# A change to a kernel

A Trainium2 kernel in raw Bass. Each change is traced through the code before it is run; then its result is given, and at the end why.

## The inputs

From the reference program:

~~~python
D_MODEL = 1024
BATCH = 1
SEQ = 1024
DEPTH = 1
N_MEM = 256
EPS = 1e-6
NEG_INF = -1e30
Q_BLOCK = 128
MLA_HEADS = 8
MLA_NOPE = 64
MLA_ROPE = 32
MLA_V = 64
MLA_Q_RANK = 256
MLA_KV_RANK = 128
ROPE_THETA = 10000.0
NSA_HEADS = 8
NSA_KV_GROUPS = 2
NSA_HD = 64
CMP_LEN = 32
CMP_STRIDE = 16
CMP_HIDDEN = 128
SLC_LEN = 64
SLC_TOPK = 16
WIN = 512
FORCE_SCORE = 1e9
REL_BUCKETS = 32
REL_MAX_EXACT = 16
REL_MAX_DIST = 512
MEM_HEADS = 4
MEM_HD = 64
N_EXPERTS = 32
TOP_K = 4
D_FF = 1024
SWIGLU_LIMIT = 7.0
SWIGLU_ALPHA = 1.702
MOE_BLOCK = 128
D_MIX = MLA_HEADS * MLA_V + NSA_HEADS * NSA_HD
IN_SPLIT_SIZES = (MLA_Q_RANK, MLA_KV_RANK, MLA_ROPE, NSA_HEADS * NSA_HD) + (NSA_KV_GROUPS * NSA_HD,) * 6 + (3 * NSA_HEADS,)
IN_COLS = sum(IN_SPLIT_SIZES)
kernel_name = "hymba_mla_nsa_t5bias_memxattn_gptoss_moe"
~~~

The reference program's inputs, by name, type and shape:

~~~text
x: float32 [1, 1024, 1024]
mem: float32 [1, 256, 1024]
g_attn_norm: float32 [1, 1024]
w_in: float32 [1, 1024, 1720]
g_cq: float32 [1, 256]
w_uq: float32 [1, 256, 768]
g_ckv: float32 [1, 128]
w_ukv: float32 [1, 128, 1024]
g_q_mla: float32 [1, 96]
g_k_mla: float32 [1, 96]
cmp_k_pos: float32 [1, 32, 64]
cmp_k_w1: float32 [1, 32, 64, 128]
cmp_k_w2: float32 [1, 128, 64]
cmp_v_pos: float32 [1, 32, 64]
cmp_v_w1: float32 [1, 32, 64, 128]
cmp_v_w2: float32 [1, 128, 64]
g_q_nsa: float32 [1, 64]
g_k_nsa: float32 [1, 64]
rel_table: float32 [32, 8]
g_out_mla: float32 [1, 512]
g_out_nsa: float32 [1, 512]
w_out: float32 [1, 1024, 1024]
g_mem_norm: float32 [1, 1024]
g_mem_src: float32 [1, 1024]
w_mq: float32 [1, 1024, 256]
w_mkv: float32 [1, 1024, 512]
g_mq: float32 [1, 64]
g_mk: float32 [1, 64]
w_mo: float32 [1, 256, 1024]
g_moe_norm: float32 [1, 1024]
router_w: float32 [1, 1024, 32]
router_b: float32 [1, 32]
w_gate_up: float32 [1, 32, 1024, 2048]
b_gate_up: float32 [1, 32, 2048]
w_down: float32 [1, 32, 1024, 1024]
b_down: float32 [1, 32, 1024]
~~~

## The kernel

This version passes the check below. Parts that the changes do not touch are left out, as marked.

~~~python
from contextlib import ExitStack
import numpy as np
import concourse.bass as bass
from concourse import mybir
F32 = mybir.dt.float32
U32 = mybir.dt.uint32
I32 = mybir.dt.int32
ALU = mybir.AluOpType
ACT = mybir.ActivationFunctionType
AX = mybir.AxisListType
P = 128
D = 1024
S = 1024
NT = S // P
KD = D // P
EPS = 1e-6
NEG = -1e30
HM, NOPE, ROPE, VD = 8, 64, 32, 64
QK = NOPE + ROPE
QR, KVR = 256, 128
HN, G, HD = 8, 2, 64
# ... lines 22 to 26 left out
N_MEM, MH, MHD = 256, 4, 64
NE, TOPK, FF = 32, 4, 1024
LIMIT, ALPHA = 7.0, 1.702
# ... lines 30 to 34 left out
PASS = 256
NPASS = NE + (S * TOPK - NE) // PASS
NOBODY = 1 << 20
CAP = S
CREDIT = 16
# ... lines 40 to 43 left out
    def __init__(self, eng, sem, turn=0, per=0):
        self.eng, self.sem, self.base, self.per, self.n = eng, sem, turn * per, per, 0
# ... lines 46 to 51 left out
def bcast(ap, shape):
    return ap.to_broadcast(shape)
def hold(eng, sem):
    eng.sem_inc(sem)
# ... lines 56 to 58 left out
    e.sb = lambda n, s, d=F32: ctx.enter_context(nc.sbuf_tensor(n, s, d))
    e.sems, e.plain_sems = [], []
    def sem(name):
        e.sems.append(nc.alloc_semaphore(name=name))
        return e.sems[-1]
# ... lines 64 to 71 left out
    e.sem = sem
    e.ps = ctx.enter_context(nc.psum_tensor("ps" + str(nc.next_id()), [P, 8, 512], F32))
# ... lines 74 to 76 left out
        sb, sem, ps = add_tools(nc, e, ctx)
# ... lines 78 to 82 left out
        s_in, s_tab, s_rows, s_rowsum = sem("u_in"), sem("u_table"), sem("u_rows"), sem("u_row_done")
        s_out = sem("u_rev_stored")
# ... lines 85 to 118 left out
        sb, sem, ps = add_tools(nc, e, ctx)
# ... lines 120 to 124 left out
        ident = sb("ident_a", [P, P])
# ... lines 126 to 396 left out
def stage_compress(nc, e):
    with ExitStack() as ctx:
        sb, sem, ps = add_tools(nc, e, ctx)
        ident = sb("ident_c", [P, P])
# ... lines 401 to 414 left out
        s_in, s_ps, s_dv, s_act, s_out = (sem("c_" + n) for n in ("in", "pe", "dve", "act", "stored"))
        with nc.Block() as block:
# ... lines 417 to 465 left out
            def _(dve):
                n = [0]
                def step(ins):
                    ins.then_inc(s_dv, 1)
                    n[0] += 1
                    dve.wait_ge(s_dv, CREDIT + n[0])
# ... lines 472 to 491 left out
def stage_attend(nc, e):
# ... lines 493 to 507 left out
    with ExitStack() as ctx:
        sb, sem, ps = add_tools(nc, e, ctx)
        plain = e.dma_sem
        ident = sb("ident_t", [P, P])
# ... lines 512 to 528 left out
        s_s, s_m, s_p, s_o, s_y, s_dch = (plain("t_" + n) for n in ("scores", "max", "probs", "out", "y", "dve_chain"))
# ... lines 530 to 549 left out
        with nc.Block() as block:
            @block.gpsimd
            def _(pool):
                pool.memset(sc[:, :, :, :], 0.0).then_inc(s_set, 1)
            @block.sync
            def _(sp):
# ... lines 556 to 563 left out
                def load_nsa(hp):
                    k, g = hp % 2, hp // 2
                    sp.dma_start(qn[:, k, :], e.d_qn_flat[2 * hp:2 * hp + 2].rearrange("h d n -> (h d) n")).then_inc(s_ln[k], 16)
                    for h in range(2):
                        half = slice(h * HD, (h + 1) * HD)
# ... lines 569 to 600 left out
            def _(pe):
                def scores(u):
# ... lines 603 to 609 left out
                    for piece, c0, w in pieces(u):
                        if piece >= 2:
                            pe.wait_ge(s_m, 2 * (piece - 1))
                        for h in range(2):
                            half = slice(h * HD, (h + 1) * HD)
                            out = ps[:, 2 * (piece % 2) + h, 0:w]
                            cols = slice(lo + c0, lo + c0 + w)
                            rows = slice(q * P, (q + 1) * P)
# ... lines 618 to 624 left out
                def turn(u, g):
# ... lines 626 to 633 left out
                def values(u):
# ... lines 635 to 641 left out
                    for n, t in enumerate(ts):
                        for h in range(2):
                            out = ps[h * VD:(h + 1) * VD, 6 + u % 2, 0:P]
                            cols = slice(n * P, (n + 1) * P)
# ... lines 646 to 680 left out
            def _(act):
# ... lines 682 to 708 left out
            def _(dve):
                n = [0]
                def step(ins):
                    ins.then_inc(s_dch, 1)
                    n[0] += 1
                    dve.wait_ge(s_dch, n[0])
# ... lines 715 to 773 left out
def stage_memory(nc, e):
    with ExitStack() as ctx:
        sb, sem, ps = add_tools(nc, e, ctx)
        MT = N_MEM // P
        ident = sb("ident_m", [P, P])
# ... lines 779 to 784 left out
        kk = sb("kk", [P, MH, MHD])
        none = sb("none", [P, 2 * NE * CAP // P], U32)
        s_in, s_pe, s_act, s_dv, s_z, s_k = (sem("m_" + n) for n in ("in", "pe", "act", "dve", "rows_unused", "key"))
        with nc.Block() as block:
            @block.sync
            def _(sp):
# ... lines 791 to 799 left out
            def _(pool):
# ... lines 801 to 803 left out
            def _(act):
# ... lines 805 to 813 left out
            def _(dve):
                n = [0]
                def step(ins):
                    ins.then_inc(s_dv, 1)
                    n[0] += 1
                    dve.wait_ge(s_dv, CREDIT + n[0])
# ... lines 820 to 844 left out
            def _(pe):
# ... lines 846 to 859 left out
def stage_mix(nc, e):
    with ExitStack() as ctx:
        sb, sem, ps = add_tools(nc, e, ctx)
        NX = NT
        ident, before, ones = sb("ident_x", [P, P]), sb("before", [P, P]), sb("ones", [P, P])
# ... lines 865 to 885 left out
        s_y, s_x = [sem(f"x_y{i}") for i in range(2)], [sem(f"x_x{i}") for i in range(NX)]
        s_h3st = [sem(f"x_h3_stored{i}") for i in range(2)]
        s_sc, s_dv, s_ak = e.dma_sem("x_scattered"), sem("x_dve"), sem("x_act")
# ... lines 889 to 895 left out
        with nc.Block() as block:
            @block.sync
            def _(sp):
# ... lines 899 to 931 left out
            def _(pool):
# ... lines 933 to 943 left out
            def _(act):
                n = [0]
                def step(ins):
                    ins.then_inc(s_ak, 1)
                    n[0] += 1
                    act.wait_ge(s_ak, C + n[0])
# ... lines 950 to 980 left out
            def _(dve):
                n = [0]
                def step(ins):
                    ins.then_inc(s_dv, 1)
                    n[0] += 1
                    dve.wait_ge(s_dv, C + n[0])
                def wait(name, k, per=1):
                    dve.wait_ge(m[name], C + per * (k + 1))
                def halves(ap):
                    return ap.rearrange("p (c n) -> p c n", c=2)
                def turned(dst, src, gain):
                    d4 = dst.rearrange("p (c n) d -> p c n d", c=2)
                    s4 = src.rearrange("p c (n d) -> p c n d", d=P)
                    if gain is None:
                        return dve.tensor_copy(d4, s4)
                    return dve.tensor_tensor(d4, s4, bcast(gain.rearrange("p (c n) -> p c n", c=2).unsqueeze(3), [P, 2, 4, P]), ALU.mult)
# ... lines 997 to 1093 left out
            def _(pe):
                def wait(name, k, per=1):
                    if k is not None and k >= 0:
                        pe.wait_ge(m[name], C + per * (min(k, NT - 1) + 1))
                def turn(src, bank):
# ... lines 1099 to 1106 left out
                for t in range(NT + DEEP - 1):
# ... lines 1108 to 1112 left out
                    if b is not None:
# ... lines 1114 to 1117 left out
                        project(h2T, w_mq, slice(0, MH * MHD), 6).then_inc(m["q"], 1)
                    if d is not None:
                        wait("h3", d)
                        wait("p", t - 2, MH)
                        turn(h3[:, d % 2, :], 4).then_inc(m["h3T"], 1)
# ... lines 1123 to 1129 left out
                    if d is not None:
                        wait("h3Td", d)
                        wait("gmT", d - 1)
                        project(h3T, rw, slice(0, NE), 7).then_inc(m["lg"], 1)
# ... lines 1134 to 1145 left out
                    if a is not None:
                        project(yT, w_out, slice(512, 1024), 3).then_inc(m["o1"], 1)
# ... lines 1148 to 1154 left out
                    if d is not None:
# ... lines 1156 to 1158 left out
                        pe.transpose(ps[0:NE, 7, 2 * NE:2 * NE + P], gm[:, :], ident[:, :]).then_inc(m["rk"], 1)
# ... lines 1160 to 1179 left out
                    if c is not None:
# ... lines 1181 to 1183 left out
                        project(oT, w_mo, slice(512, 1024), 1, n=2).then_inc(m["mo"], 1)
                    if a is not None:
                        wait("h2", a)
                        wait("x3", t - 3)
                        turn(h2[:, :], 2).then_inc(m["h2T"], 1)
def stage_plan(nc, e):
    with ExitStack() as ctx:
# ... lines 1191 to 1198 stand in the diff
            def _(pool):
                give_credit(pool, e.sems)
            @block.sync
# ... lines 1202 to 1209 stand in the diff
            @block.vector
            def _(dve):
                n = [0]
                def step(ins):
                    ins.then_inc(s_dv, 1)
# ... lines 1215 to 1221 stand in the diff
                for k in range(1, CAP // PASS):
                    step(dve.tensor_scalar(a[:, :], cnt[:, :], float(k * PASS), None, ALU.is_gt))
                    step(dve.tensor_tensor(npas[:, :], npas[:, :], a[:, :], ALU.add))
                step(dve.tensor_tensor_scan(ends[:, :], ones[:, :], npas[:, :], 0.0, ALU.mult, ALU.add))
# ... lines 1226 to 1233 left out
                step(dve.tensor_reduce(r[:, 3:4], a[:, :], AX.X, ALU.add))
                step(dve.tensor_tensor(r[:, 6:7], r[:, 3:4], r[:, 2:3], ALU.subtract))
                step(dve.tensor_scalar(r[:, 6:7], r[:, 6:7], 0.0, None, ALU.max))
# ... lines 1237 to 1243 stand in the diff
        NCH = 4
        JD = FF // P
        CF = FF // NCH
        FULL, HALF, QUARTER = P, P // 2, P // 4
        ident = sb("ident_e", [P, P])
        wg = sb("wg", [P, NCH, KD, 512])
        wd = sb("wd", [P, NCH, 2, D])
        src, dst = sb("src", [P, 2, 2], U32), sb("dst", [P, 2, 2], U32)
# ... lines 1252 to 1258 stand in the diff
            ("ident", "source_rows", "target_rows", "rowsT", "rowsT_copied", "rows_set"))
# ... lines 1260 to 1287 stand in the diff
                return
            half = len(sizes) // 2
            with eng.If(n > sizes[half - 1]):
# ... lines 1291 to 1317 stand in the diff
                sp.dma_start(ident[:, :], e.c_ident).then_inc(s_id, 16)
                with sp.Fori(0, NPASS) as i:
                    n = rows_left(sp, i)
                    ex = expert(sp, i)
# ... lines 1322 to 1336 stand in the diff
                sp.wait_ge(s_all, NPASS)
                for t in range(NT):
                    if t >= NCH:
                        sp.wait_ge(s_free, t - NCH + 1)
                    sp.dma_start(wg[:, t % NCH, :, :].rearrange("p a b -> p (a b)"),
                                 e.d_ys[t * P * TOPK:(t + 1) * P * TOPK, :].rearrange("(p k) n -> p (k n)", k=TOPK)).then_inc(s_yr[t % NCH], 16)
            @block.gpsimd
            def _(pool):
                give_credit(pool, e.sems)
                def gather(i):
# ... lines 1347 to 1350 left out
                    for b in range(2):
                        pool.indirect_dma_start(out=xg[:, b, :], out_offset=None, in_=e.d_h3, bounds_check=S - 1, oob_is_err=False,
                                                in_offset=bass.IndirectOffsetOnAxis(ap=src[:, b, 0:1], axis=0)).then_inc(s_x, 16)
# ... lines 1354 to 1356 left out
                with pool.Fori(0, NPASS) as i:
                    n = rows_left(pool, i)
                    with pool.If(n > 0):
# ... lines 1360 to 1362 left out
                        pool.wait_ge(s_y, CREDIT + 2 * i + 2)
                        hold(pool, e.pool_passed)
                        for b in range(2):
                            pool.indirect_dma_start(out=e.d_ys, out_offset=bass.IndirectOffsetOnAxis(ap=dst[:, b, 1:2], axis=0),
                                                    in_=ys[:, b, :], in_offset=None, bounds_check=S * TOPK - 1, oob_is_err=False).then_inc(s_st, 16)
                        pool.wait_ge(s_st, 32 * i + 32)
                        pool.sem_inc(s_sd)
                        pool.sem_inc(s_all)
            @block.scalar
# ... lines 1372 to 1391 stand in the diff
                            act.wait_ge(s_x, 32 * i + 32)
                            hold(act, e.act_passed)
                            sources(i + 1, first_slot(act, i + 1))
                            act.wait_ge(s_sd, CREDIT + i)
                            hold(act, e.act_passed)
# ... lines 1397 to 1416 stand in the diff
                act.wait_ge(s_out, 16 * NT)
            @block.vector
            def _(dve):
                dve.memset(aT[:, :, :], 0.0).then_inc(s_xset, 1)
                dve.memset(ys[:, :, :], 0.0).then_inc(s_xset, 1)
                dve.wait_ge(s_xset, CREDIT + 3)
                with dve.Fori(0, NPASS) as i:
                    n = rows_left(dve, i)
                    with dve.If(n > 0):
# ... lines 1426 to 1446 stand in the diff
                                wait(s_u)
# ... lines 1448 to 1470 stand in the diff
                    for k in range(TOPK):
                        if TOPK * t + k:
                            dve.wait_ge(s_sum, TOPK * t + k)
                        dve.scalar_tensor_tensor(e.x3[:, t, :], yr[:, k, :], e.g4[:, t, k:k + 1], e.x3[:, t, :], ALU.mult, ALU.add).then_inc(s_sum, 1)
                    dve.wait_ge(s_sum, TOPK * t + TOPK)
                    dve.sem_inc(s_free)
            @block.tensor
            def _(pe):
                def turn_rows(i, nb, busy=None):
                    pe.wait_ge(s_x, 32 * i + 32)
# ... lines 1481 to 1573 stand in the diff
        e.d_qm, e.d_km, e.d_vm = d("d_qm", [HM, QK, S]), d("d_km", [HM, QK, S]), d("d_vm", [HM, S, VD])
        e.d_qn_flat = d("d_qn", [HN, HD, S])
        e.d_qn = [e.d_qn_flat[p::2] for p in range(2)]
        e.d_kn, e.d_cn = d("d_kn", [2, G * HD, S]), d("d_cn", [2, G * HD, S])
        e.d_vn = [d("d_vs", [G, S, HD]), d("d_vw", [G, S, HD])]
# ... lines 1579 to 1585 stand in the diff
        stage_setup(nc, e)
        stage_memory(nc, e)
# ... lines 1588 to 1594 left out
def shape_constants():
# ... lines 1596 to 1602 left out
    half = ROPE // 2
# ... lines 1604 to 1606 left out
    return {
# ... lines 1608 to 1616 left out
        "c_post2": f([QK ** -0.5] * HM + [1.0] * HM),
        "c_cvalid": f((np.arange(P) >= CMP_LEN - 1)[:, None]),
# ... lines 1619 to 1624 stand in the diff
    import concourse.bacc as bacc
    from concourse.bass_utils import run_bass_kernel_spmd as run
# ... lines 1627 to 1629 left out
    dram = {name: nc.dram_tensor("in_" + name, a.shape, mybir.dt.from_np(a.dtype), kind="ExternalInput").ap()
# ... lines 1631 to 1633 left out
    e.g_ckv, e.w_ukv, e.g_q_mla, e.g_k_mla, e.cmp_k_pos, e.cmp_k_w1 = (dram[n] for n in 'g_ckv w_ukv g_q_mla g_k_mla cmp_k_pos cmp_k_w1'.split())
    e.cmp_k_w2, e.cmp_v_pos, e.cmp_v_w1, e.cmp_v_w2, e.g_q_nsa, e.g_k_nsa = (dram[n] for n in 'cmp_k_w2 cmp_v_pos cmp_v_w1 cmp_v_w2 g_q_nsa g_k_nsa'.split())
    e.rel_table, e.g_out_mla, e.g_out_nsa, e.w_out, e.g_mem_norm, e.g_mem_src = (dram[n] for n in 'rel_table g_out_mla g_out_nsa w_out g_mem_norm g_mem_src'.split())
    e.w_mq, e.w_mkv, e.g_mq, e.g_mk, e.w_mo, e.g_moe_norm = (dram[n] for n in 'w_mq w_mkv g_mq g_mk w_mo g_moe_norm'.split())
# ... lines 1638 to 1644 stand in the diff
    return r.results[0]["out_0"]
~~~

## The check

Each version is built for the chip and then run in the instruction-level simulator with its race detector on. The run must end, and the outputs must be finite and agree with the reference within bounds. A version can fail by a data race, a semaphore race, a deadlock, NaN or inf, wrong values, a read of memory that it has not written, or a refusal by the build. The simulator fills memory that was never written with NaN and refuses most reads of bytes that still belong to an earlier tile. The race detector takes semaphore waits and drains, with what follows from them, as order. Queue order serves between TensorE's matmuls and transposes, except in the row-tile case below; on another engine it does not order a compute instruction's write after an earlier compute instruction's read, whatever the distance. It also counts as data races, when nothing orders them, two engines on one PSUM bank and 32-partition quadrant, reads included; two matmuls from different row tiles of one tiling mode into one bank and quadrant; and two Pool instructions in which different Q7 cores both read or both write the same 16 partitions, the cores being counted from each operand's start partition. A wait on an engine's compute instruction covers its earlier compute instructions. Most reads of SBUF or PSUM bytes last written under another tensor's name are refused, padding included.

## Change 1, to the kernel above

~~~diff
--- before.py
+++ after.py
@@ -1191,8 +1191,9 @@
         sb, sem, ps = add_tools(nc, e, ctx)
         iota, pidx, ones = sb("iota_p", [P, NE]), sb("pidx", [P, 1]), sb("ones_p", [P, NE])
         a, npas, ends, done, eq = (sb(n, [P, NE]) for n in ("a", "npas", "ends", "donep", "eq"))
-        r = sb("r", [P, 8])
-        plan = sb("plan_f", [P, 4], I32)
+        r = sb("r", [P, 12])
+        steps, over = sb("steps", [P, 4, 6]), sb("over", [P, 3, 6])
+        plan = sb("plan_f", [P, 8], I32)
         s_in, s_dv, s_out = sem("p_in"), sem("p_dve"), sem("p_out")
         with nc.Block() as block:
             @block.gpsimd
@@ -1202,8 +1203,9 @@
             def _(sp):
                 sp.dma_start(iota[:, :], e.c_iota.partition_broadcast(P)).then_inc(s_in, 16)
                 sp.dma_start(pidx[:, :], e.c_pidx).then_inc(s_in, 16)
-                sp.wait_ge(s_dv, CREDIT + 25)
-                sp.dma_start(e.d_plan.rearrange("(p n) -> p n", n=4), plan[:, :]).then_inc(s_out, 16)
+                sp.dma_start(steps[:, :, :], e.c_steps.partition_broadcast(P)).then_inc(s_in, 16)
+                sp.wait_ge(s_dv, CREDIT + 28)
+                sp.dma_start(e.d_plan.rearrange("(p n) -> p n", n=8), plan[:, :]).then_inc(s_out, 16)
                 sp.wait_ge(s_out, CREDIT + 16)
                 sp.dma_start(e.plan[:, :], e.d_plan.rearrange("(o n) -> o n", o=1)).then_inc(s_out, 16)
                 sp.wait_ge(s_out, CREDIT + 32)
@@ -1215,7 +1217,7 @@
                     n[0] += 1
                     dve.wait_ge(s_dv, CREDIT + n[0])
                 cnt = e.cnt
-                dve.wait_ge(s_in, CREDIT + 32)
+                dve.wait_ge(s_in, CREDIT + 48)
                 step(dve.memset(ones[:, :], 1.0))
                 step(dve.memset(r[:, :], 0.0))
                 step(dve.tensor_scalar(npas[:, :], cnt[:, :], 0.0, None, ALU.is_gt))
@@ -1237,7 +1239,10 @@
                 step(dve.tensor_scalar(r[:, 4:5], r[:, 0:1], float(NE - 1), None, ALU.min))
                 step(dve.scalar_tensor_tensor(r[:, 5:6], r[:, 4:5], float(CAP), r[:, 2:3], ALU.mult, ALU.add))
                 step(dve.tensor_scalar(r[:, 5:6], r[:, 5:6], float(NE * CAP - PASS), None, ALU.min))
-                step(dve.tensor_copy(plan[:, :], r[:, 4:8]))
+                step(dve.tensor_scalar(over[:, 0, :], steps[:, 0, :], r[:, 6:7], None, ALU.is_lt))
+                step(dve.tensor_tensor(steps[:, 1:4, :], steps[:, 1:4, :], bcast(over[:, 0:1, :], [P, 3, 6]), ALU.mult))
+                step(dve.tensor_reduce(r[:, 7:10], steps[:, 1:4, :], AX.X, ALU.add))
+                step(dve.tensor_copy(plan[:, :], r[:, 4:12]))
 def stage_experts(nc, e):
     with ExitStack() as ctx:
         sb, sem, ps = add_tools(nc, e, ctx)
@@ -1252,7 +1257,7 @@
         xg, xT = sb("xg", [P, 2, D]), sb("xT_e", [P, KD, PASS])
         bias = sb("bias", [P, 2 * FF])
         gu, gg, ss, uu, vv = sb("gu", [P, 2 * CF]), sb("gg", [P, CF]), sb("ss", [P, CF]), sb("uu", [P, CF]), sb("vv", [P, CF])
-        aa = sb("aa", [P, 2, CF])
+        aa = sb("aa", [P, 7, CF])
         aT = sb("aT", [P, JD, PASS])
         ys = sb("ys_e", [P, 2, D])
         s_id, s_src, s_dst, s_xT, s_xTc, s_xset = (sem("e_" + n) for n in
@@ -1260,28 +1265,26 @@
         s_x, s_st = e.dma_sem("e_rows"), e.dma_sem("e_stored")
         s_wg = [sem(f"e_wg{c}") for c in range(NCH)]
         s_wd = [sem(f"e_wd{c}") for c in range(NCH)]
-        s_bias, s_gu, s_rd, s_g, s_u, s_v, s_sig, s_a, s_aT, s_aTc = (sem("e_" + n) for n in
-            ("bias", "gate_up", "gate_up_read", "gate", "up", "product", "sigmoid", "act", "actT", "actT_copied"))
-        s_down, s_y, s_sd = (sem("e_" + n) for n in ("down", "y", "scatter_done"))
+        s_bias, s_g, s_u, s_v, s_sig = (sem("e_" + n) for n in ("bias", "gate", "up", "product", "sigmoid"))
+        s_gu, s_rd, s_a, s_aT, s_aTc = ({k: sem(f"e_{n}_{k}") for k in "qghf"} for n in ("gate_up", "gate_up_read", "act", "actT", "actT_copied"))
+        s_down = [sem(f"e_down{b}") for b in range(2)]
+        s_y, s_sd = sem("e_y"), sem("e_scatter_done")
         s_all = e.dma_sem("e_all_scattered")
         s_yr, s_sum, s_free, s_out = [e.dma_sem(f"f_in{b}") for b in range(NCH)], e.dma_sem("f_sum"), e.dma_sem("f_read"), e.dma_sem("f_stored")
         U = 8
-        W = 16
-        F0 = [(FULL, c, 0) for c in range(NCH)]
-        ARMS = {HALF: [(HALF, 0, 0), (HALF, 1, 0)],
-                HALF + QUARTER: [(QUARTER, 0, HALF), (HALF, 0, 0), (HALF, 1, 0)],
-                FULL: F0,
-                FULL + QUARTER: [(QUARTER, 0, FULL)] + F0,
-                FULL + HALF: [(HALF, 0, FULL), (HALF, 1, FULL)] + F0,
-                2 * FULL: [(FULL, c, b * P) for c in range(NCH) for b in range(2)]}
-        WEIGHTS_USED = {HALF: (8, 8), HALF + QUARTER: (1, 7, 8), FULL: (4, 4, 4, 4), FULL + QUARTER: (1, 3, 4, 4, 4),
-                        FULL + HALF: (1, 1, 2, 4, 4, 4), 2 * FULL: (2,) * 8}
+        SEG = {"q": (P // 4, 192, 1), "g": (P // 2, 192, 2), "h": (P // 2, 128, 2), "f": (P, 0, 4)}
+        BANK = {"q": (1,), "g": (0, 1), "h": (0, 1), "f": (0, 1, 0, 1)}
+        AA = {"q": (4,), "g": (5, 6), "h": (2, 3), "f": (0, 1, 0, 1)}
+        ACT_BANK = {"q": (2,), "g": (2, 4), "h": (3, 7), "f": (6, 7, 6, 7)}
+        ARMS = {64: "h", 96: "qh", 128: "f", 160: "qf", 192: "hf", 224: "qhf", 256: "ghf"}
         def rows_left(eng, i):
-            return eng.value_load(e.plan[0:1, bass.ds(4 * i + 2, 1)], min_val=0, max_val=CAP)
+            return eng.value_load(e.plan[0:1, bass.ds(8 * i + 2, 1)], min_val=0, max_val=CAP)
         def expert(eng, i):
-            return eng.value_load(e.plan[0:1, bass.ds(4 * i, 1)], min_val=0, max_val=NE - 1)
+            return eng.value_load(e.plan[0:1, bass.ds(8 * i, 1)], min_val=0, max_val=NE - 1)
         def first_slot(eng, i):
-            return eng.value_load(e.plan[0:1, bass.ds(4 * i + 1, 1)], min_val=0, max_val=NE * CAP - PASS)
+            return eng.value_load(e.plan[0:1, bass.ds(8 * i + 1, 1)], min_val=0, max_val=NE * CAP - PASS)
+        def flag(eng, i, n):
+            return eng.value_load(e.plan[0:1, bass.ds(8 * i + 3 + n, 1)], min_val=0, max_val=1)
         def by_rows(eng, n, body, sizes=tuple(sorted(ARMS))):
             if len(sizes) == 1:
                 body(sizes[0])
@@ -1291,27 +1294,14 @@
                 by_rows(eng, n, body, sizes[half:])
             with eng.Else():
                 by_rows(eng, n, body, sizes[:half])
-        def by_blocks(eng, n, body):
-            with eng.If(n > P):
-                with eng.If(n > P + P // 2):
-                    body((P, P))
-                with eng.Else():
-                    body((P, P // 2))
-            with eng.Else():
-                with eng.If(n > P // 2):
-                    body((P,))
-                with eng.Else():
-                    body((P // 2,))
-        def last(m, arm):
-            return m == len(arm) - 1
-        def count(m, arm):
-            return U - len(arm) + 1 if last(m, arm) else 1
-        def added(m, arm):
-            return U - len(arm) + 1 if m == len(arm) - 2 else 1
-        def turned(m, arm):
-            return m + 1 if m < len(arm) - 2 else U - len(arm) + 1 + m
-        def bank_of(m, arm):
-            return (m + len(arm)) % 2
+        def units(rows):
+            return [(k, j) for k in ARMS[rows] for j in range(SEG[k][2])]
+        def absent(rows):
+            return [k for k in "qghf" if k not in ARMS[rows]]
+        def upto(rows, m):
+            return U if m == len(units(rows)) - 1 else m + 1
+        def count(rows, m):
+            return U - m if m == len(units(rows)) - 1 else 1
         with nc.Block() as block:
             @block.sync
             def _(sp):
@@ -1322,15 +1312,19 @@
                     with sp.If(n > 0):
                         one = bass.ds(ex, 1)
                         for c in range(NCH):
-                            sp.wait_ge(s_gu, CREDIT + W * i + 4 * (c + 1) - W)
+                            sp.wait_ge(s_gu["h"], CREDIT + 2 * i + c // 2 + 1 - 2)
+                            hold(sp, e.sp_passed)
+                            sp.wait_ge(s_gu["f"], CREDIT + 4 * i + c + 1 - 4)
                             hold(sp, e.sp_passed)
                             sp.dma_start(wg[:, c, :, :], e.w_gate_up[0][one, :, c * 512:(c + 1) * 512].rearrange("o (k p) n -> p (o k) n", p=P)).then_inc(s_wg[c], 16)
-                        sp.wait_ge(s_rd, CREDIT + U * i)
-                        hold(sp, e.sp_passed)
+                        for k in "qghf":
+                            sp.wait_ge(s_rd[k], CREDIT + SEG[k][2] * i)
+                            hold(sp, e.sp_passed)
                         sp.dma_start(bias[:, :], e.b_gate_up[0][one, :].rearrange("o n -> (o n)").partition_broadcast(P)).then_inc(s_bias, 16)
                         for c in range(NCH):
-                            sp.wait_ge(s_down, CREDIT + NCH * i + c + 1 - NCH)
-                            hold(sp, e.sp_passed)
+                            for b in range(2):
+                                sp.wait_ge(s_down[b], CREDIT + NCH * i + c + 1 - NCH)
+                                hold(sp, e.sp_passed)
                             sp.dma_start(wd[:, c, :, :], e.w_down[0][one, c * 256:(c + 1) * 256, :].rearrange("o (p k) n -> p (o k) n", p=P)).then_inc(s_wd[c], 16)
                     with sp.Else():
                         sp.sem_inc(s_all)
@@ -1372,20 +1366,34 @@
             def _(act):
                 def sources(i, slot):
                     act.dma_start(src[:, :, :], e.d_tok[bass.ds(slot, PASS), :].rearrange("(b p) o -> p b o", p=P)).then_inc(s_src, 16)
-                def copy_rows(i, w):
+                def copy_rows(i, moves):
                     for k in range(4):
                         act.wait_ge(s_xT, CREDIT + 4 * i + k + 1)
-                        act.wait_ge(s_gu, CREDIT + W * i)
-                        act.activation(xT[:, 2 * k:2 * k + 2, 0:w], ps[:, 7 - k % 2, :].rearrange("p (k n) -> p k n", k=2)[:, :, 0:w], ACT.Copy).then_inc(s_xTc, 1)
-                def copy_act(i, m, arm):
-                    kind, c, t0 = arm[m]
-                    act.wait_ge(s_aT, CREDIT + U * i + turned(m, arm))
+                        for s in "hf":
+                            act.wait_ge(s_gu[s], CREDIT + SEG[s][2] * i)
+                        for at, to, w in moves:
+                            cp = act.activation(xT[:, 2 * k:2 * k + 2, to:to + w], ps[:, 7 - k % 2, :].rearrange("p (k n) -> p k n", k=2)[:, :, at:at + w], ACT.Copy)
+                        cp.then_inc(s_xTc, 1)
+                def next_rows(i, n):
+                    with act.If(n > P):
+                        with act.If(n > P + P // 4):
+                            copy_rows(i, [(0, 0, PASS)])
+                        with act.Else():
+                            copy_rows(i, [(0, 0, P), (P, 192, P // 4)])
+                    with act.Else():
+                        with act.If(n > 3 * P // 4):
+                            copy_rows(i, [(0, 0, P)])
+                        with act.Else():
+                            copy_rows(i, [(0, P, 3 * P // 4)])
+                def copy_act(i, k, j):
+                    kind, t0, per = SEG[k]
+                    act.wait_ge(s_aT[k], CREDIT + per * i + j + 1)
                     groups = P // kind
-                    out = aT[:, 2 * c * groups:2 * (c + 1) * groups, t0:t0 + kind].rearrange("p (g f) n -> p f g n", f=2)
-                    act.activation(out, ps[:, 6 + bank_of(m, arm), 0:2 * P].rearrange("p (f g n) -> p f g n", f=2, n=kind), ACT.Copy).then_inc(s_aTc, added(m, arm))
+                    out = aT[:, 2 * j * groups:2 * (j + 1) * groups, t0:t0 + kind].rearrange("p (g f) n -> p f g n", f=2)
+                    act.activation(out, ps[:, ACT_BANK[k][j], 0:2 * P].rearrange("p (f g n) -> p f g n", f=2, n=kind), ACT.Copy).then_inc(s_aTc[k], 1)
                 with nc.allow_non_contiguous_dma("row numbers"):
                     sources(0, first_slot(act, 0))
-                    copy_rows(0, PASS)
+                    next_rows(0, rows_left(act, 0))
                     with act.Fori(0, NPASS) as i:
                         n, after = rows_left(act, i), rows_left(act, i + 1)
                         with act.If(n > 0):
@@ -1397,20 +1405,24 @@
                             slot = first_slot(act, i)
                             act.dma_start(dst[:, :, :], e.d_tok[bass.ds(slot, PASS), :].rearrange("(b p) o -> p b o", p=P)).then_inc(s_dst, 16)
                             def sigmoids(rows):
-                                arm = ARMS[rows]
-                                for m in range(len(arm)):
-                                    act.wait_ge(s_g, CREDIT + U * i + (U if last(m, arm) else m + 1))
-                                    act.activation(ss[:, :], gg[:, :], ACT.Sigmoid, scale=ALPHA).then_inc(s_sig, count(m, arm))
-                                    if m:
-                                        copy_act(i, m - 1, arm)
+                                for k in absent(rows):
+                                    act.sem_inc(s_aTc[k], SEG[k][2])
+                                for m, (k, j) in enumerate(units(rows)):
+                                    act.wait_ge(s_g, CREDIT + U * i + upto(rows, m))
+                                    act.activation(ss[:, :], gg[:, :], ACT.Sigmoid, scale=ALPHA).then_inc(s_sig, count(rows, m))
+                                    if k == "f" and j:
+                                        copy_act(i, "f", j - 1)
+                                for k, j in (("q", 0), ("g", 0), ("g", 1), ("h", 0)):
+                                    if k in ARMS[rows]:
+                                        copy_act(i, k, j)
                             by_rows(act, n, sigmoids)
-                            with act.If(after > P):
-                                copy_rows(i + 1, PASS)
-                            with act.Else():
-                                copy_rows(i + 1, P)
-                            def last_copy(rows):
-                                copy_act(i, len(ARMS[rows]) - 1, ARMS[rows])
-                            by_rows(act, n, last_copy)
+                            next_rows(i + 1, after)
+                            def last_copies(rows):
+                                if "f" in ARMS[rows]:
+                                    copy_act(i, "f", 3)
+                                if "h" in ARMS[rows]:
+                                    copy_act(i, "h", 1)
+                            by_rows(act, n, last_copies)
                 for t in range(NT):
                     act.wait_ge(s_sum, TOPK * t + TOPK)
                     act.dma_start(e.out[0, t * P:(t + 1) * P, :], e.x3[:, t, :]).then_inc(s_out, 16)
@@ -1426,21 +1438,22 @@
                         dve.wait_ge(s_bias, CREDIT + 16 * i + 16)
                         hold(dve, e.dve_passed)
                         def activate(rows):
-                            arm = ARMS[rows]
-                            used = 0
-                            for m, (kind, c, t0) in enumerate(arm):
+                            for k in absent(rows):
+                                dve.sem_inc(s_rd[k], SEG[k][2])
+                                dve.sem_inc(s_a[k], SEG[k][2])
+                            for m, (k, j) in enumerate(units(rows)):
                                 def wait(s):
-                                    dve.wait_ge(s, CREDIT + U * i + (U if last(m, arm) else m + 1))
-                                add = count(m, arm)
-                                used += WEIGHTS_USED[rows][m]
+                                    dve.wait_ge(s, CREDIT + U * i + upto(rows, m))
+                                add = count(rows, m)
+                                kind, t0, per = SEG[k]
                                 groups = P // kind
-                                dve.wait_ge(s_gu, CREDIT + W * i + used)
+                                dve.wait_ge(s_gu[k], CREDIT + per * i + j + 1)
                                 for g in range(groups):
                                     part = slice(g * kind, (g + 1) * kind)
-                                    cols = slice((c * groups + g) * 512, (c * groups + g + 1) * 512)
-                                    read = dve.tensor_tensor(gu[part, :], ps[part, bank_of(m, arm), :], bias[part, cols], ALU.add)
-                                read.then_inc(s_rd, add)
-                                wait(s_rd)
+                                    cols = slice((j * groups + g) * 512, (j * groups + g + 1) * 512)
+                                    read = dve.tensor_tensor(gu[part, :], ps[part, BANK[k][j], :], bias[part, cols], ALU.add)
+                                read.then_inc(s_rd[k], 1)
+                                dve.wait_ge(s_rd[k], CREDIT + per * i + j + 1)
                                 dve.tensor_scalar(gg[:, :], gu[:, 0::2], LIMIT, None, ALU.min).then_inc(s_g, add)
                                 dve.tensor_scalar(uu[:, :], gu[:, 1::2], LIMIT, -LIMIT, ALU.min, ALU.max).then_inc(s_u, add)
                                 wait(s_g)
@@ -1448,23 +1461,27 @@
                                 dve.scalar_tensor_tensor(vv[:, :], uu[:, :], 1.0, gg[:, :], ALU.add, ALU.mult).then_inc(s_v, add)
                                 wait(s_v)
                                 wait(s_sig)
-                                dve.tensor_tensor(aa[:, bank_of(m, arm), :], vv[:, :], ss[:, :], ALU.mult).then_inc(s_a, add)
-                                if not last(m, arm):
-                                    wait(s_a)
+                                dve.tensor_tensor(aa[:, AA[k][j], :], vv[:, :], ss[:, :], ALU.mult).then_inc(s_a[k], 1)
+                                if m < len(units(rows)) - 1:
+                                    dve.wait_ge(s_a[k], CREDIT + per * i + j + 1)
                         by_rows(dve, n, activate)
+                        def take(b, bank, add, halves=False):
+                            if halves:
+                                for h in range(2):
+                                    done = dve.tensor_copy(ys[0:P // 2, b, h * 512:(h + 1) * 512], ps[h * P // 2:(h + 1) * P // 2, bank, :])
+                            else:
+                                done = dve.tensor_copy(ys[:, b, :].rearrange("p (c n) -> p c n", c=2), ps[:, bank:bank + 2, :])
+                            done.then_inc(s_y, add)
                         def evict(rows):
                             dve.wait_ge(s_sd, CREDIT + i)
-                            dve.wait_ge(s_down, CREDIT + NCH * i + NCH)
-                            for b, r in enumerate(rows):
-                                if r == P and len(rows) == 2:
-                                    dve.tensor_copy(ys[:, b, :].rearrange("p (c n) -> p c n", c=2), ps[:, 2 + 2 * b:4 + 2 * b, :]).then_inc(s_y, 1)
-                                else:
-                                    halves = [ps[0:r, 2 + 2 * b, :], ps[r:2 * r, 2 + 2 * b, :] if r < P else ps[:, 3 + 2 * b, :]]
-                                    for h in range(2):
-                                        done = dve.tensor_copy(ys[0:r, b, h * 512:(h + 1) * 512], halves[h])
-                                        if len(rows) == 1 or h == 1:
-                                            done.then_inc(s_y, 1)
-                        by_blocks(dve, n, evict)
+                            first = "f" in ARMS[rows]
+                            if first:
+                                dve.wait_ge(s_down[0], CREDIT + NCH * i + NCH)
+                                take(0, 2, 1 if len(ARMS[rows]) > 1 else 2)
+                            if ARMS[rows] != "f":
+                                dve.wait_ge(s_down[1], CREDIT + NCH * i + NCH)
+                                take(int(first), 4, 1 if first else 2, halves=rows in (64, 160, 192))
+                        by_rows(dve, n, evict)
                 for t in range(NT):
                     yr = wg[:, t % NCH, :, :].rearrange("p (k c) n -> p k (c n)", k=TOPK)
                     dve.wait_ge(s_yr[t % NCH], 16 * (t // NCH + 1))
@@ -1481,93 +1498,143 @@
                     for k in range(4):
                         pe.wait_ge(s_xTc, CREDIT + 4 * i + max(k - 1, 0))
                         if k == 1 and busy is not None:
-                            pe.wait_ge(s_aTc, busy)
+                            pe.wait_ge(s_aTc["f"], busy)
                         for kk in range(2):
                             for b in range(nb):
                                 c = 2 * k + kk
                                 mm = pe.transpose(ps[:, 7 - k % 2, kk * PASS + b * P:kk * PASS + (b + 1) * P], xg[:, b, c * P:(c + 1) * P], ident[:, :])
                         mm.then_inc(s_xT, 1)
-                def turn_act(bank):
+                def turn_act(k, j):
                     for f in range(2):
-                        mm = pe.transpose(ps[:, 6 + bank, f * P:(f + 1) * P], aa[:, bank, f::2], ident[:, :])
-                    return mm
+                        mm = pe.transpose(ps[:, ACT_BANK[k][j], f * P:(f + 1) * P], aa[:, AA[k][j], f::2], ident[:, :])
+                    mm.then_inc(s_aT[k], 1)
                 pe.wait_ge(s_id, CREDIT + 16)
                 turn_rows(0, 2)
                 with pe.Fori(0, NPASS) as i:
                     n, after = rows_left(pe, i), rows_left(pe, i + 1)
                     with pe.If(n > 0):
                         pe.wait_ge(s_xTc, CREDIT + 4 * i + 4)
-                        pe.wait_ge(s_rd, CREDIT + U * i)
                         hold(pe, e.pe_passed)
-                        def gate_up(rows):
-                            arm = ARMS[rows]
-                            loaded = 0
-                            for m, (kind, c, t0) in enumerate(arm):
-                                groups = P // kind
-                                while loaded < (c + 1) * groups:
-                                    pe.wait_ge(s_wg[loaded], CREDIT + 16 * i + 16)
-                                    loaded += 1
-                                if m >= 2:
-                                    pe.wait_ge(s_rd, CREDIT + U * i + m - 1)
-                                for k in range(KD):
-                                    for g in range(groups):
-                                        mm = pe.matmul(ps[g * kind:(g + 1) * kind, bank_of(m, arm), :], xT[:, k, t0:t0 + kind], wg[:, c * groups + g, k, :],
-                                                       start=(k == 0), stop=(k == KD - 1))
-                                mm.then_inc(s_gu, WEIGHTS_USED[rows][m])
-                                if m:
-                                    pe.wait_ge(s_a, CREDIT + U * i + m)
-                                    if m >= 3:
-                                        pe.wait_ge(s_aTc, CREDIT + U * i + m - 2)
-                                    turn_act(bank_of(m - 1, arm)).then_inc(s_aT, added(m - 1, arm))
-                            pe.wait_ge(s_aTc, CREDIT + U * i + len(arm) - 2)
-                            hold(pe, e.pe_passed)
-                        by_rows(pe, n, gate_up)
-                        with pe.If(after > P):
-                            turn_rows(i + 1, 2, CREDIT + U * i + U - 1)
+                        hasq, hasg, hash_ = (flag(pe, i, f) for f in range(3))
+                        def loaded(c):
+                            pe.wait_ge(s_wg[c], CREDIT + 16 * i + 16)
+                        def unit(k, j):
+                            kind, t0, per = SEG[k]
+                            groups = P // kind
+                            for c in range(j * groups, (j + 1) * groups):
+                                loaded(c)
+                            for kk in range(KD):
+                                for g in range(groups):
+                                    mm = pe.matmul(ps[g * kind:(g + 1) * kind, BANK[k][j], :], xT[:, kk, t0:t0 + kind], wg[:, j * groups + g, kk, :],
+                                                   start=(kk == 0), stop=(kk == KD - 1))
+                            mm.then_inc(s_gu[k], 1)
+                        def none(k):
+                            pe.sem_inc(s_gu[k], SEG[k][2])
+                            pe.sem_inc(s_aT[k], SEG[k][2])
+                        with pe.If(hasq > 0):
+                            unit("q", 0)
                         with pe.Else():
-                            turn_rows(i + 1, 1, CREDIT + U * i + U - 1)
-                        pe.wait_ge(s_aTc, CREDIT + U * i + U - 1)
+                            none("q")
+                        with pe.If(hasg > 0):
+                            unit("g", 0)
+                            unit("g", 1)
+                        with pe.Else():
+                            none("g")
+                        with pe.If(hash_ > 0):
+                            pe.wait_ge(s_rd["g"], CREDIT + 2 * i + 1)
+                            unit("h", 0)
+                            pe.wait_ge(s_rd["g"], CREDIT + 2 * i + 2)
+                            pe.wait_ge(s_rd["q"], CREDIT + i + 1)
+                            unit("h", 1)
+                        with pe.Else():
+                            none("h")
+                        with pe.If(n > 3 * P // 4):
+                            for j in range(4):
+                                if j == 0:
+                                    pe.wait_ge(s_rd["h"], CREDIT + 2 * i + 1)
+                                elif j == 1:
+                                    pe.wait_ge(s_rd["h"], CREDIT + 2 * i + 2)
+                                    pe.wait_ge(s_rd["q"], CREDIT + i + 1)
+                                else:
+                                    pe.wait_ge(s_rd["f"], CREDIT + 4 * i + j - 1)
+                                unit("f", j)
+                                if j:
+                                    pe.wait_ge(s_a["f"], CREDIT + 4 * i + j)
+                                    if j == 3:
+                                        pe.wait_ge(s_aTc["f"], CREDIT + 4 * i + 1)
+                                    turn_act("f", j - 1)
+                        with pe.Else():
+                            none("f")
                         pe.wait_ge(s_y, CREDIT + 2 * i)
                         hold(pe, e.pe_passed)
-                        def down(rows):
-                            def whole(b, c):
+                        with pe.If(hasq > 0):
+                            pe.wait_ge(s_a["q"], CREDIT + i + 1)
+                            turn_act("q", 0)
+                        with pe.If(hasg > 0):
+                            for j in range(2):
+                                pe.wait_ge(s_a["g"], CREDIT + 2 * i + j + 1)
+                                turn_act("g", j)
+                        with pe.If(hash_ > 0):
+                            pe.wait_ge(s_a["h"], CREDIT + 2 * i + 1)
+                            turn_act("h", 0)
+                        pe.wait_ge(s_aTc["f"], CREDIT + 4 * i + 2)
+                        hold(pe, e.pe_passed)
+                        with pe.If(after > P):
+                            turn_rows(i + 1, 2, CREDIT + 4 * i + 3)
+                        with pe.Else():
+                            turn_rows(i + 1, 1, CREDIT + 4 * i + 3)
+                        pe.wait_ge(s_aTc["f"], CREDIT + 4 * i + 3)
+                        hold(pe, e.pe_passed)
+                        for k, have in (("q", 1), ("g", 2), ("h", 1)):
+                            pe.wait_ge(s_aTc[k], CREDIT + SEG[k][2] * i + have)
+                            hold(pe, e.pe_passed)
+                        def last_turn(k, j):
+                            pe.wait_ge(s_a[k], CREDIT + SEG[k][2] * i + SEG[k][2])
+                            pe.wait_ge(s_xTc, CREDIT + 4 * i + 4 + 3)
+                            turn_act(k, j)
+                            pe.wait_ge(s_aTc[k], CREDIT + SEG[k][2] * i + SEG[k][2])
+                        def whole(b, turn):
+                            for c in range(NCH):
+                                pe.wait_ge(s_wd[c], CREDIT + 16 * i + 16)
+                                if c == 2:
+                                    last_turn(*turn)
                                 for h in range(2):
                                     for j in (2 * c, 2 * c + 1):
                                         mm = pe.matmul(ps[:, 2 + 2 * b + h, :], aT[:, j, b * P:(b + 1) * P], wd[:, c, j % 2, h * 512:(h + 1) * 512],
                                                        start=(j == 0), stop=(j == JD - 1))
-                                return mm
-                            def half(b, c):
-                                r = P // 2
+                                mm.then_inc(s_down[b], 1)
+                        def half(t0, turn):
+                            r = P // 2
+                            for c in range(NCH):
+                                pe.wait_ge(s_wd[c], CREDIT + 16 * i + 16)
+                                if c == 2 and turn:
+                                    last_turn(*turn)
                                 for j in (2 * c, 2 * c + 1):
                                     for h in range(2):
-                                        mm = pe.matmul(ps[h * r:(h + 1) * r, 2 + 2 * b, :], aT[:, j, b * P:b * P + r], wd[:, c, j % 2, h * 512:(h + 1) * 512],
+                                        mm = pe.matmul(ps[h * r:(h + 1) * r, 4, :], aT[:, j, t0:t0 + r], wd[:, c, j % 2, h * 512:(h + 1) * 512],
                                                        start=(j == 0), stop=(j == JD - 1))
-                                return mm
-                            for c in range(NCH):
-                                pe.wait_ge(s_wd[c], CREDIT + 16 * i + 16)
-                                if c == 2:
-                                    pe.wait_ge(s_a, CREDIT + U * i + U)
-                                    pe.wait_ge(s_xTc, CREDIT + 4 * i + 4 + 3)
-                                    turn_act(1).then_inc(s_aT, 1)
-                                    pe.wait_ge(s_aTc, CREDIT + U * i + U)
-                                for b, r in enumerate(rows):
-                                    if r == P:
-                                        mm = whole(b, c)
-                                    elif b == 0:
-                                        mm = half(b, c)
-                                if rows[-1] == P or len(rows) == 1:
-                                    mm.then_inc(s_down, 1)
-                            if rows == (P, P // 2):
-                                for c in range(NCH):
-                                    half(1, c).then_inc(s_down, 1)
-                        by_blocks(pe, n, down)
+                                mm.then_inc(s_down[1], 1)
+                        with pe.If(n > 3 * P // 4):
+                            whole(0, ("f", 3))
+                        with pe.Else():
+                            pe.sem_inc(s_down[0], NCH)
+                        with pe.If(hash_ > 0):
+                            with pe.If(hasq + hasg > 0):
+                                whole(1, ("h", 1))
+                            with pe.Else():
+                                half(128, ("h", 1))
+                        with pe.Else():
+                            with pe.If(hasq > 0):
+                                half(192, None)
+                            with pe.Else():
+                                pe.sem_inc(s_down[1], NCH)
 def program(nc, e):
     with ExitStack() as ctx:
         keep = lambda n, s, d=F32: ctx.enter_context(nc.sbuf_tensor(n, s, d))
         e.kTm = keep("kTm", [P, 2, N_MEM])
         e.vmem = keep("vmem", [P, N_MEM // P, MH, MHD])
         e.cnt = keep("cnt", [P, NE])
-        e.plan = keep("plan", [1, 4 * P], I32)
+        e.plan = keep("plan", [1, 8 * P], I32)
         e.pe_passed = e.act_passed = e.dve_passed = e.pool_passed = e.sp_passed = ctx.enter_context(nc.semaphore("passed"))
         d = lambda n, s, t=F32: nc.dram_tensor(n, s, t, kind="Internal").ap()
         e.d_rev = d("d_rev", [2, HN + 1, REV])
@@ -1579,7 +1646,7 @@
         e.d_gt = d("d_gt", [S, HN * 3])
         e.d_ck, e.d_cv = d("d_ck", [G, HD, NCMP]), d("d_cv", [G, NCMP, HD])
         e.d_y, e.d_h3 = d("d_y", [S, D]), d("d_h3", [S, D])
-        e.d_tok, e.d_ys, e.d_plan = d("d_tok", [NE * CAP, 2], U32), d("d_ys", [S * TOPK, D]), d("d_plan", [4 * P], I32)
+        e.d_tok, e.d_ys, e.d_plan = d("d_tok", [NE * CAP, 2], U32), d("d_ys", [S * TOPK, D]), d("d_plan", [8 * P], I32)
         e.d_bias = d("d_bias", [2 * (HN + 1), P, REV])
         e.rev_copied = ctx.enter_context(nc.semaphore("rev_copied"))
         e.bias_rows = lambda k, h, c0, w: bass.AP(e.d_bias.tensor, (k * (HN + 1) + h) * P * REV + c0 + P - 1, [[REV - 1, P], [1, w]])
@@ -1619,6 +1686,7 @@
         "c_iota": f(np.arange(NE)),
         "c_ebase": f(np.arange(NE) * CAP),
         "c_pidx": f(np.arange(P)[:, None]),
+        "c_steps": f([[64, 96, 128, 160, 192, 224], [1, -1, 1, -1, 1, -1], [0, 0, 0, 0, 0, 1], [0, -1, 0, 1, 0, 0]]),
         "c_tok": np.stack([np.repeat(np.arange(S), TOPK), np.arange(S * TOPK)], 1).reshape(S, TOPK, 2).astype(np.uint32),
     }
 def kernel(**inputs):
@@ -1638,7 +1706,7 @@
     e.router_w, e.router_b, e.w_gate_up, e.b_gate_up, e.w_down, e.b_down = (dram[n] for n in 'router_w router_b w_gate_up b_gate_up w_down b_down'.split())
     e.c_onehot, e.c_negrow, e.c_negwin, e.c_ident, e.c_before = (dram[n] for n in 'c_onehot c_negrow c_negwin c_ident c_before'.split())
     e.c_ones, e.c_trig, e.c_inv_d, e.c_post, e.c_post2, e.c_cvalid = (dram[n] for n in 'c_ones c_trig c_inv_d c_post c_post2 c_cvalid'.split())
-    e.c_iota, e.c_ebase, e.c_pidx, e.c_tok = (dram[n] for n in 'c_iota c_ebase c_pidx c_tok'.split())
+    e.c_iota, e.c_ebase, e.c_pidx, e.c_tok, e.c_steps = (dram[n] for n in 'c_iota c_ebase c_pidx c_tok c_steps'.split())
     e.out = nc.dram_tensor("out_0", (1, S, D), F32, kind="ExternalOutput").ap()
     program(nc, e)
     r = run(nc, [{"in_" + name: a for name, a in arrays.items()}], core_ids=[0])
~~~

### Trace

1. Hunks in order.
- Plan buffers: `r` goes to [P, 12], `plan` to [P, 8] I32; `steps` and `over` are new.
- Plan DMA: `c_steps` is loaded. `s_in` goes 32→48 and the `s_dv` target 25→28.
- Plan tail: three flag steps are added and the copy takes `r[:, 4:12]`.
- Experts setup: `aa` has 7 slots, semaphores are kept per segment q/g/h/f, and banks come from `BANK` and `ACT_BANK`. `flag` is added and the plan stride is 8.
- SP: waits on `s_gu["h"]`, `s_gu["f"]`, all four `s_rd`, and two `s_down`.
- ACT: `next_rows` moves rows to per-segment columns of `xT`; `copy_act` works by segment.
- DVE: `activate` runs by segment. `take` evicts PSUM banks 2-3 or 4-5.
- PE: branches on `hasq`, `hasg`, `hash_` and `n > 96`.
- Program and constants: plan size 8·P, and `c_steps` of 4 rows by 6.

2. Plan counts. One copy step is replaced by four, so 25 becomes 28 and SP's `CREDIT + 28` matches. Three 16-increments give 48 on `s_in`, which matches DVE's wait. `step` waits after each instruction, so the chain on `over`, `steps` and `r` is ordered. The sp DMA writes all of `steps` before DVE reads row 0. `over[:, 0, :]` is written before its broadcast read. These counts close.

3. Column layout. `plan[:, :]` takes r columns 4..11: 4 is the expert, 5 the slot, 6 the row count, and 7, 8, 9 the flags. `flag` reads `8 * i + 3 + n`, which is r column 7+n, so `hasq`, `hasg`, `hash_` are columns 7, 8, 9. Columns 10 and 11 come from the memset of `r`. `e.plan` is [1, 8·P], which fits the DRAM tensor. The stride agrees everywhere.

4. Do the flag values agree with `ARMS`? `over` is 1 where the threshold is below n. The thresholds are 64, 96, 128, 160, 192, 224.
- q, deltas [1,-1,1,-1,1,-1]: 0, 1, 0, 1, 0, 1, 0 over the seven ranges. `ARMS` has q in 96, 160 and 224, so this agrees.
- g, deltas [0,0,0,0,0,1]: 1 only for n > 224. Agrees.
- h, deltas [0,-1,0,1,0,0]: 0 for n ≤ 96, -1 for 96 < n ≤ 160, 0 for n > 160. `ARMS` wants h at 64, 96, 192, 224 and 256, so the values should be 1, 1, 0, 0, 1, 1, 1.

5. Could a base of 1 come from elsewhere? `tensor_reduce(r[:, 7:10], steps[:, 1:4, :], AX.X, ALU.add)` overwrites column 9, so any earlier content is lost. Only the copy follows it, and the count of 28 leaves no room for another step. The plan is cast as it stands. `hash_` is therefore never 1, and is -1 for n in 97..160 although `flag` declares `min_val=0`. How that bound is enforced is not printed.

6. What do the engines do when n ≤ 64? PE goes to `none("q")`, `none("g")`, `none("h")` and `none("f")`. `none("h")` adds 2 to `s_gu["h"]` and 2 to `s_aT["h"]` with no matmul. DVE chooses by n, not by flag: `ARMS[64]` is "h". It waits `s_gu["h"] >= CREDIT + 2i + 1`, which passes, and reads `ps[part, 0, :]`. On the first pass nothing in this stage has written bank 0: `turn_rows` writes banks 7 and 6 only. `ps` is a new tensor per `add_tools`, so whatever the bank holds belongs to another name. The read is refused.

7. n in 65..96: q goes to bank 1, h is again skipped, and DVE still reads banks 0 and 1 for h. In the down phase PE takes `half(192, None)`, which writes bank 4 only. DVE runs `take(0, 4, 2)` with no halves, as 96 is not in (64, 160, 192), reading `ps[:, 4:6, :]`. Bank 5 is written only by `whole(1, ...)`, which needs `hash_ > 0`. It is never written on any pass.

8. n > 160, with earlier f passes. Banks 0 and 1 then hold old f products, so the h read is stale but finite. ACT's `copy_act(i, "h", 0)` reads bank 3, left by `whole(0)`. For 161..192, with q and g both 0, PE does `sem_inc(s_down[1], NCH)` and DVE reads bank 4. That was written whole only if an earlier pass took `half`. For 193..256, `take(1, 4, 1)` reads banks 4 and 5, and bank 5 is unwritten as in step 7.

9. n in 97..160: if -1 compares as not above 0, h is rightly skipped. Arm 128 uses f alone; arm 160 uses q with `half(192, None)`. Such passes may come out right. The average load is 1024·4/32 = 128, so a clean run would need all 32 experts in this band. Nothing printed guarantees that, and ranges above and below are ordinary.

10. Does the missing segment hang something first? With n ≤ 96, PE waits `s_aTc["h"] >= CREDIT + 2i + 1`; ACT supplies it from `copy_act(i, "h", 0)`, whose `s_aT["h"]` was raised by `none`. `s_aTc["f"]` gets 4 from ACT's `absent` loop. With n > 160, `unit("f", 0)` waits `s_rd["h"]`, which DVE raises after its read. SP's `s_down[0]` and `s_down[1]` reach NCH by sem_inc. No cycle appears.

11. Is there a race first? The wrong h read of bank 0 precedes f0 by `s_rd["h"]`. ACT's read of bank 3 precedes `whole` by the `s_aTc["h"]` wait. ACT's h1 read of bank 7 follows the f3 copy in last_copies. The next bank-7 write sits behind `s_a["f"]` when the next pass has more than 96 rows, and behind `s_a["q"]` when it has 65 to 96. In those cases these are ordered.

12. Space. Stage tensors: wg 64 KiB, wd 32, xg 8, xT 8, bias 8, gu and the four halves 6, aa 7, aT 8, ys 8, about 149.5 with the identity. Kept tensors, with x3 at 32 KiB and plan at 4, bring about 190, under 208. Operands start at legal partitions. The build stands on what is printed.

13. Weighing. The missing base of 1 in the h flag is certain. Its first visible effect is DVE or ACT reading PSUM that this stage never wrote: bank 0 if an early expert is small or large, bank 4 or 5 at eviction. Wrong values would follow only if every bank read had been written, which bank 5 cannot be. A check of -1 against the declared range could stop the run earlier. The forecast is a refused read of unwritten PSUM.

Verdict before the run: it reads memory that it has not written, or goes out of bounds (chance of passing: 4 in 100).

### Result

The version read memory that it had not written, or went out of bounds.

~~~text
RuntimeError: Attempt to read data for psum tensor ps11278 (id: 8) accessed memory that's potentially conflicting with
  - ps9093 (line 73, 
~~~

## Trying a fix

Steps 4 to 6 found this fault: the `h` flag has no base of 1, so `none("h")` releases a read of a bank never written in this stage. The cut message fits: ps11278 is likely this stage's PSUM tensor, ps9093 an earlier one allocated at line 73.

~~~diff
--- before.py
+++ after.py
@@ -1205,5 +1205,5 @@
                 sp.dma_start(pidx[:, :], e.c_pidx).then_inc(s_in, 16)
                 sp.dma_start(steps[:, :, :], e.c_steps.partition_broadcast(P)).then_inc(s_in, 16)
-                sp.wait_ge(s_dv, CREDIT + 28)
+                sp.wait_ge(s_dv, CREDIT + 29)
                 sp.dma_start(e.d_plan.rearrange("(p n) -> p n", n=8), plan[:, :]).then_inc(s_out, 16)
                 sp.wait_ge(s_out, CREDIT + 16)
@@ -1243,4 +1243,5 @@
                 step(dve.tensor_tensor(steps[:, 1:4, :], steps[:, 1:4, :], bcast(over[:, 0:1, :], [P, 3, 6]), ALU.mult))
                 step(dve.tensor_reduce(r[:, 7:10], steps[:, 1:4, :], AX.X, ALU.add))
+                step(dve.tensor_scalar(r[:, 9:10], r[:, 9:10], 1.0, None, ALU.add))
                 step(dve.tensor_copy(plan[:, :], r[:, 4:12]))
 def stage_experts(nc, e):
~~~

Column 9 becomes 1, 1, 0, 0, 1, 1, 1 over the seven ranges, which is where `ARMS` has h, so PE, DVE and ACT take the same segments and every evicted bank is written first. The extra step makes 29, and SP's wait follows it. No space is added. The remaining risk is a race or count on the h paths, hidden until now; the recount of `s_down`, `s_aTc` and `s_rd` finds none. Chance of passing: 85 in 100.

The patched version passed the check.

The pass bears out the cause and the count of 29: the added instruction goes through `step`, and SP's wait was moved with it. The patch cures the fault, since column 9 is now 1 wherever `ARMS` has h, and nothing of the change is given up. The pass does not show that every row range occurred in these inputs, and the patched version was not run on a chip.

## Why change 1 failed

A semaphore raised on a skipped branch promises no data, so the conditions by which producer and readers choose must agree for every row count. Before the change PE, DVE and ACT all chose their arms from n, through `by_rows` and `by_blocks`; afterwards PE alone chose h by a computed flag. On a chip (not run) the h products would also be skipped and leftover PSUM used: wrong values, by the code.

The trace in hindsight. Steps 4 to 6 decided it: the h sums of 0 and -1, no later base, and `none("h")` releasing DVE. The message as printed names neither the bank nor the reading engine, so which of the reads in steps 6 to 8 was refused stays open.

Step 8 is false in applying "Banks 0 and 1 then hold old f products" to all n > 160: above 224 `unit("g", 0)` and `unit("g", 1)` rewrite both first, and for 193 to 224 `unit("q", 0)` rewrites bank 1. For 161 to 192, bank 1 holds q products if a pass of 65 to 96 rows came after the last f pass.

Step 13 is false in "only if every bank read had been written, which bank 5 cannot be": arms 64 and 192 use `halves` and never read bank 5. Its list also omits bank 3, and its "bank 0" is wrong above 224 rows, where `unit("g", 0)` has written that bank. Step 9's "all 32 experts" is too strong, since `npas` is 0 for an expert with no rows. Step 10's "by sem_inc" holds only for skipped branches; `whole` and `half` raise `s_down` in the others, and its conclusion stands.

The declaration of `x3` is in left-out lines; its printed uses agree with step 12's 32 KiB. The result settles that the build accepted the kernel and that the declared range did not stop the run before the refused read. By the code, the eviction faults of steps 7 and 8 are gone in the patched version.

To carry over. When one engine branches on computed flags and others on the row count, evaluate each flag for every range, the one below the first threshold included, and compare it with the table the others use; a skip that raises the same semaphores keeps a mismatch from showing as a hang.
